# A change to a kernel

A Trainium2 kernel in Tile. Each change is traced through the code before it is run; then its result is given, and at the end why.

## The inputs

From the reference program:

~~~python
D_MODEL = 1024
BATCH = 1
SEQ = 512
DEPTH = 2
HEAD_DIM = 64
A_WIDTH = D_MODEL // 2
A_HEADS = A_WIDTH // HEAD_DIM
CHUNK = 128
B_WIDTH = D_MODEL // 2
CONV_WIDTH = 31
IN_WIDTH = 2 * A_WIDTH + 2 * B_WIDTH
ATTN_HEADS = D_MODEL // HEAD_DIM
DILATED_PATTERNS = ((128, 1), (512, 4), (2048, 16))
BLOCK = 128
ROPE_THETA = 10000.0
D_FF = 2816
FFN_CONV_WIDTH = 3
EPS = 1e-6
NEG = -1e30
NSA_Q_HEADS = 6
NSA_KV_HEADS = 2
NSA_HPG = NSA_Q_HEADS // NSA_KV_HEADS
NSA_WIDTH = NSA_Q_HEADS * HEAD_DIM
N_BRANCH = 3
NSA_KV_COLS = N_BRANCH * 2 * NSA_KV_HEADS * HEAD_DIM
CMP_BLOCK = 32
CMP_STRIDE = 16
CMP_HIDDEN = 64
SEL_BLOCK = 64
SEL_TOP_N = 16
WINDOW = 512
FORCE_SCORE = 1.0e4
GLA_HEADS = 6
GLA_DK = 32
GLA_DV = 64
GLA_WIDTH = GLA_HEADS * GLA_DV
GLA_GATE_RANK = 16
GLA_GATE_NORM = 16.0
GLA_CHUNK = 64
POOL_WINDOWS = (2, 4, 8, 16)
POOL_GROUPS = 4
POOL_GROUP = 64
POOL_WIDTH = POOL_GROUPS * POOL_GROUP
MIX_WIDTH = NSA_WIDTH + GLA_WIDTH + POOL_WIDTH
D_FF_2 = 4 * D_MODEL
def setup_inputs(seed=0):
    out = dict(first_inputs(seed))
    for name, value in second_inputs(seed + 1).items():
        if name != "x":
            out[name + "_2"] = value
    return out
def setup_inputs(seed=0):
    import zlib
    import numpy as np
    out = dict(_drawn_inputs(seed))
    spreads = {}
    factors = {'even_norm_g': 2.928,
     'even_b_in': 2.966,
     'even_v_ln_g': 8.0,
     'even_v_ln_b': 8.0,
     'even_b_s': 5.792,
     'even_conv_ln_g': 4.707,
     'even_conv_ln_b': 5.315,
     'odd_norm_g': 8.0,
     'ffn_norm_g': 2.909,
     'ffn_conv_b': 2.888,
     'cmp_pos_2': 22.687,
     'gla_b_gate_2': 8.0,
     'gla_norm_g_2': 23.32,
     'pool_scale_2': 22.406,
     'cmp_w1_2': 2.687}
    for name, (base, spread) in spreads.items():
        noise = np.random.default_rng([zlib.crc32(name.encode()), seed]).standard_normal(out[name].shape)
        drawn = base * np.exp(spread * noise) if base else spread * noise
        out[name] = jnp.asarray(drawn.astype(out[name].dtype))
    for name, factor in factors.items():
        out[name] = (out[name] * factor).astype(out[name].dtype)
    return out
~~~

## The kernel

This version passes the check below. Parts that the changes do not touch are left out, as marked.

~~~python
from collections import deque
from contextlib import ExitStack
import numpy as np
import concourse.bass as bass
import concourse.tile as tile
from concourse import mybir
from concourse._compat import with_exitstack
F32 = mybir.dt.float32
F32R = mybir.dt.float32r
AF = mybir.ActivationFunctionType
OP = mybir.AluOpType
S = 512
# ... lines 13 to 38 left out
    at = {}
# ... lines 40 to 62 left out
T_CMPK, T_CMPV, T_SLCK, T_WINK, T_Q, T_GQA, T_GKA, T_GB, T_PU, T_OG = 0, 1, 2, 3, 4, 7, 8, 9, 10, 12
# ... lines 64 to 80 left out
def _weights(inp):
    segs = []
    def add(name, w, pieces, per=8, order=None):
# ... lines 84 to 89 left out
        add(name, w, [piece(m, k) for m, k in mk], 8, order)
# ... lines 91 to 114 left out
    for l in range(2):
# ... lines 116 to 122 left out
        rows = sum([_r(t * 64, 64) + _r((3 + t) * 64, 64) for t in range(3)], []) + _r(384, 640)
# ... lines 124 to 134 left out
def _columns(inp):
# ... lines 136 to 160 left out
    for l in range(2):
        add(f"fw{l}", np.asarray(inp["ffn_conv_w"][l]).T.reshape(44, 128, 3).transpose(1, 0, 2).reshape(128, 132))
        add(f"fb{l}", cm(inp["ffn_conv_b"][l]))
        bg = np.asarray(inp["gla_b_gate_2"][l])
# ... lines 165 to 228 left out
def pack(inp):
# ... lines 230 to 239 left out
    rows = np.stack([inp["even_b_in"][0][512:1024], inp["even_v_ln_g"][0], inp["even_v_ln_b"][0]])
# ... lines 241 to 257 left out
        self.tiles = {}
# ... lines 259 to 294 left out
class Engine:
    def __init__(self, eng, name, clock):
        self.eng, self.name, self.clock = eng, name, clock
    def _cost(self, op, out, ins):
        n = out.free_size() if callable(out.free_size) else out.free_size
        if self.name == "PE":
# ... lines 301 to 303 left out
            rows = out.partition_size() if callable(out.partition_size) else out.partition_size
# ... lines 305 to 315 left out
    def __getattr__(self, op):
        fn = getattr(self.eng, op)
        def call(*a, **k):
            r = fn(*a, **k)
            if op == "dma_start":
                out = a[0]
                src = a[1]
# ... lines 323 to 325 left out
            aps = [x for x in a if hasattr(x, "free_size")] + [v for kk, v in k.items() if hasattr(v, "free_size") and kk != "accum_out"]
            outs = aps[:1] + ([k["accum_out"]] if k.get("accum_out") is not None else [])
# ... lines 328 to 331 left out
def tile_kernel(ctx, tc, aps, out, plan, where):
    nc = tc.nc
    clk = Clock()
    V, A, G, T = [Engine(e, n, clk) for e, n in ((nc.vector, "DVE"), (nc.scalar, "ACT"), (nc.gpsimd, "POOL"), (nc.tensor, "PE"))]
# ... lines 336 to 338 left out
    def f(ap):
        return ap.bitcast(F32)
# ... lines 341 to 350 left out
    rope_c, rope_s, mask = page("rope_c"), page("rope_s"), page("mask")
# ... lines 352 to 366 left out
    def fewer_pages(n):
        extra = lambda: [x for x in scr if not x[2]]
        no_extra.append(1)
# ... lines 370 to 400 left out
    def spawn(g):
        fast.append([g, clk.fin])
    def queue(g):
        wait.append([g, clk.fin])
    def later(fn, *deps):
# ... lines 406 to 409 left out
        fast.append([g(), max(clk.last(d) for d in deps)])
# ... lines 411 to 426 left out
    def pump():
        any_moved, moved = False, True
        while moved:
            with tc.high_priority(0):
                moved = step(fast)
            while wait and len(slow) < MAXSLOW[0]:
                slow.append(wait.popleft())
# ... lines 434 to 452 left out
    def take(n, dt=F32, base=False, spare=0):
        while not there(n + spare, base):
            yield
        return [new_page(dt, base) for _ in range(n)]
# ... lines 457 to 459 left out
    def give(*ps):
        for p in ps:
            s = slot.pop(id(p))[0]
            scr.append((*s[:3], clk.last(p)))
        order = sorted(scr, key=lambda s: s[3])
        scr.clear()
        scr.extend(order)
# ... lines 467 to 475 left out
    def bank_task(names):
        while not free_ring(names):
            yield
        return from_ring(free_ring(names))
# ... lines 480 to 482 left out
    def free_bank(b):
        rings[owner[id(b)]].append((b, clk.last(b)))
# ... lines 485 to 489 left out
    for name, width, per, n, order in plan:
        for i in order:
            uses.append((len(blocks) + i // per, i % per * width, width))
        for b in range(-(-n // per)):
            blocks.append((name, b, min(per, n - b * per) * width))
    last_use = {}
    for i, u in enumerate(uses):
        last_use[u[0]] = i
    wpos = {"dma": 0, "split": 0, "step": 0, "block": -1}
# ... lines 499 to 503 left out
    def w_split():
        i = wpos["split"]
# ... lines 506 to 511 left out
        A.copy(h, s)
        wpos["split"] += 1
        def low():
            lows.pop(i)
            V.tensor_tensor(wlo[i % NHI][:, :w], s, f(h), OP.subtract)
# ... lines 517 to 520 left out
    def w_next():
# ... lines 522 to 524 left out
        while wpos["split"] <= min(max(bi, wpos["block"]) + LS, len(blocks) - 1):
            i = wpos["split"]
# ... lines 527 to 534 left out
    def mm3(o, lh, ll, rh, rl, start, stop):
        T.matmul(o, lh, rh, start=start, stop=False, skip_group_check=True)
        T.matmul(o, lh, rl, start=False, stop=False, skip_group_check=True)
        T.matmul(o, ll, rh, start=False, stop=stop, skip_group_check=True)
    ORDERED = {"qk": "VA", "tc0": "V", "tc1": "V", "na0": "V", "na1": "V"}
    engine = dict(V=nc.vector, A=nc.scalar, G=nc.gpsimd, T=nc.tensor)
    region = []
    def part():
# ... lines 543 to 545 left out
        if n in ORDERED:
            region.append(tc.manual_schedule(engines={engine[e].engine for e in ORDERED[n]}))
# ... lines 548 to 550 left out
    HALF = (slice(0, 256), slice(256, 512))
    def dense_t(seq, xh, xl, flag, on_done, ring="D", share=False):
# ... lines 553 to 558 left out
        cnt, bank = {}, {}
        for m, k, h in seq:
# ... lines 561 to 567 left out
            cs = slice(0, 512) if h is None else HALF[h]
# ... lines 569 to 573 left out
    def dense_n(width, flag, on_done, ring="DPOS"):
        part()
        bk = [bank_now(ring) for _ in range(NT)]
        for k in range(8):
# ... lines 578 to 580 left out
            for t in range(NT):
                sl = slice(t * 128, (t + 1) * 128)
# ... lines 583 to 586 left out
    def split(h, l, src):
        A.copy(h, src)
        yield
        V.tensor_tensor(l, src, f(h), OP.subtract)
    def rms_part(tag, m, g, adder=None):
        XH[m], XL[m] = yield from take(2, F32R, True)
        A.activation(XH[m], X[m], AF.Identity, scale=g)
# ... lines 594 to 596 left out
        V.scalar_tensor_tensor(XL[m], X[m], g, f(XH[m]), OP.mult, OP.subtract)
# ... lines 598 to 601 left out
    def stats(b, c0, src, start, stop):
        for t in range(src.shape[-1] // 128):
            T.matmul(b[:, c0 + 2 * t:c0 + 2 * t + 2], src[:, t * 128:(t + 1) * 128], ones[:, :2],
                     start=start and t == 0, stop=stop,
                     skip_group_check=True)
    def spread(b, v):
        for t in range(v.shape[-1] // 2):
            T.matmul(b[:, t * 128:(t + 1) * 128], v[:, 2 * t:2 * t + 1].to_broadcast([128, 128]), ident, start=True, stop=True,
                     skip_group_check=True)
    def rms_rstd(tag, nat=False):
        yield from until(*[(tag, m) for m in range(8)])
        b = yield from bank_task("G")
        stats(b, 0, sqacc, True, True)
        yield
        A.activation(small[:, 0:8], b[:, 0:8], AF.Sqrt, scale=1.0 / D, bias=col("eps6"))
# ... lines 617 to 619 left out
        b = yield from bank_task("G")
        spread(b, small[:, 0:8])
        yield
        A.copy(rstd, b)
# ... lines 624 to 640 left out
    class Norm:
        def __init__(self, X, n, eps, key, cs, shared, rings, centred=True, inbank=False):
# ... lines 643 to 647 left out
            shared["users"].append(self)
# ... lines 649 to 652 left out
        def bank(self):
            s = self.sh
            if not s["asked"]:
                s["asked"] = True
                s["bank"] = yield from bank_task("G")
# ... lines 658 to 660 left out
        def sums(self, c, src, stop):
            stats(self.sh["bank"], self.c0 + c, src, self.sh["fresh"], stop)
            self.sh["fresh"] = False
        def first(self, m):
            self.early.append(m)
# ... lines 666 to 670 left out
            b = yield from bank_task(self.rings[0])
# ... lines 672 to 675 left out
            if not self.inbank:
# ... lines 677 to 679 left out
                A.copy(self.C, b[:, :self.w])
# ... lines 681 to 685 left out
        def less_centre(self, b, start=False):
            T.matmul(b, cmat, self.accr[:, :self.w], start=start, stop=True, skip_group_check=True)
# ... lines 688 to 746 left out
        def finish(self):
            self.moments()
            yield
            self.r = yield from bank_task(self.rings[0])
            spread(self.r, self.cols[3])
            if self.centred:
                self.nd = yield from bank_task(self.rings[1])
# ... lines 754 to 757 left out
        def moments(self):
# ... lines 759 to 761 left out
            if self.centred:
                V.tensor_scalar(dl, b[:, c0 + 8:c0 + 8 + nt], 1.0 / feats, None, OP.mult)
                V.tensor_tensor(va, dl, dl, OP.mult)
                V.scalar_tensor_tensor(va, b[:, c0 + 16:c0 + 16 + nt], 1.0 / feats, va, OP.mult, OP.subtract)
            else:
                V.tensor_scalar(va, b[:, c0 + 16:c0 + 16 + nt], 1.0 / feats, None, OP.mult)
            A.activation(rs, va, AF.Sqrt, bias=col(self.eps))
# ... lines 769 to 799 left out
    for i in range(WARM):
        T.matmul(b[:, 0:128], cmat, cmat, start=True, stop=True)
    free_bank(b)
    V.tensor_scalar(cmat, ones, -1.0 / 256, None, OP.mult)
    def even():
# ... lines 805 to 808 left out
        with tc.tile_pool(name="even", bufs=1) as ep:
# ... lines 810 to 815 left out
            with tc.issue_after(G.tensor_copy(small[:, 77:78], X[7][:, 0:1]).ins):
# ... lines 817 to 820 left out
                G.dma_start(mask, aps["tabs"][4])
                for h in range(8):
                    G.dma_start(bs[64 * (h % 2):64 * (h % 2) + 64, h // 2, :], aps["b_s"][h].partition_broadcast(64))
            C, U, VN, E = {}, {}, {}, {}
# ... lines 825 to 834 left out
            def zb_done(m, b):
                j, s = divmod(m, 2)
                def go():
# ... lines 838 to 843 left out
                    if s == 1:
                        A.activation(p, p, AF.Sigmoid, bias=col("b_in", 12 + j))
# ... lines 846 to 851 left out
            def conv(j):
# ... lines 853 to 855 left out
                for tap in range(31):
                    src, w = hp[j][:, 2 + tap:514 + tap], cst[:, w0 + tap:w0 + tap + 1]
                    if j == 0:
                        if tap == 0:
                            A.activation(c, src, AF.Identity, scale=w, bias=col("cb", j))
                        else:
                            t = ring[tap % 3]
                            A.activation(t, src, AF.Identity, scale=w)
                            G.tensor_tensor(c, c, t, OP.add)
                    elif tap == 0:
                        V.tensor_scalar(c, src, w, col("cb", j), OP.mult, OP.add)
                    else:
                        V.scalar_tensor_tensor(c, src, w, c, OP.mult, OP.add)
# ... lines 869 to 873 left out
            def conv_pe(j):
# ... lines 875 to 879 left out
                b = yield from bank_task("O")
                for n in range(7, -1, -1):
                    o = 28 - 4 * n
                    for g in range(4):
                        w = wd[2 * (j - 2) + g // 2]
                        c = 256 * (g % 2) + 32 * n
                        T.matmul(b[32 * g:32 * g + 32, o:512], w[:, c:c + 32], R[g][:, 0:512 - o], start=n == 7, stop=n == 0,
                                 skip_group_check=True, tile_position=(0, 32 * g))
# ... lines 888 to 890 left out
                A.activation(C[j], b, AF.Identity, bias=col("cb", j))
# ... lines 892 to 894 left out
            def conv_out():
                nm = Norm(C, 4, "eps6", "cln", slice(0, 512), new_shared(), "PO")
# ... lines 897 to 905 left out
                for j in range(4):
                    nm.apply(j)
                    A.activation(C[j], C[j], AF.Silu, scale=col("clg", j), bias=col("clb", j))
                    MH[4 + j], ML[4 + j] = yield from take(2, F32R)
                    yield from split(MH[4 + j], ML[4 + j], C[j])
# ... lines 911 to 913 left out
            def v_done(t, b):
                def go():
                    yield from until((tag, "rstd"))
                    p, = yield from take(1)
                    VN[t] = p
# ... lines 919 to 925 left out
                    A.activation(st[:, 0:1], st[:, 7:8], AF.Sqrt, bias=col("eps6"))
                    yield
                    V.reciprocal(st[:, 0:1], st[:, 0:1])
                    V.tensor_scalar(p, p, st[:, 6:7], st[:, 0:1], OP.subtract, OP.mult)
# ... lines 930 to 933 left out
            def u_done(j, b):
                def go():
# ... lines 936 to 938 left out
                    A.activation(p, p, AF.Gelu_apprx_tanh, bias=col("b_in", j))
                    yield
                    yield from until(*[("v", t) for t in range(NT)])
                    mb = yield from bank_task("S")
                    for c in range(NT):
                        for e in range(2):
                            h = 2 * j + e
                            T.matmul(mb[64 * e:64 * e + 64, c * 128:(c + 1) * 128], VN[c][:, h * 64:h * 64 + 64],
                                     ws[:, h * 128:(h + 1) * 128], start=True, stop=True, skip_group_check=True)
# ... lines 948 to 956 left out
                    yield from split(MH[j], ML[j], q)
# ... lines 958 to 969 left out
            drop(VN, MH, ML)
        for k in range(8):
            done.discard(("mix", k))
    def ffn(l, nxt, gname, nat):
        tag = f"f{l}"
        with tc.tile_pool(name=f"ffn{l}", bufs=1) as fp:
# ... lines 976 to 980 left out
            for gi, (a, b_) in enumerate(FG1):
                E = {}
                def up_done(m, b, a=a, E=E, gi=gi):
# ... lines 984 to 986 left out
                    def go():
# ... lines 988 to 994 left out
                        A.activation(c, u[:, 4:516], AF.Identity, scale=cst[:, w0 + 2:w0 + 3], bias=col(f"fb{l}", ch))
# ... lines 996 to 1003 left out
                        else:
# ... lines 1005 to 1008 left out
                            yield from split(MH[j], ML[j], c)
# ... lines 1010 to 1015 left out
                    drop(XH, XL)
                df = lambda k, h, gi=gi: (tag, gi, k)
                if gname is None and gi == len(FG1) - 1:
                    ev = norm_block(nxt, "fin_g", None, "eps6")
                    for seq in _seq_last(n):
                        dense_t(seq, MH, ML, df, ev)
                else:
# ... lines 1023 to 1051 stand in the diff
        T.matmul(O["bank"][e][:, c0:512], values, pt, start=O["first"][e], stop=O["left"] <= 2, skip_group_check=True)
        O["first"][e] = False
        O["left"] -= 1
    def open_out(O):
        if not O["asked"]:
            O["asked"] = True
            if O["turn"] is not None:
                yield from until(O["turn"])
            first = yield from bank_task("O")
            O["bank"] = first, (yield from bank_task("O"))
        while O["bank"] is None:
            yield
    def close_out(O, flag):
        while O["left"]:
# ... lines 1066 to 1068 left out
        for e in range(2):
            A.copy(o[ROWS[e]], O["bank"][e][ROWS[1 - e]])
        yield
        for e in range(2):
            V.tensor_tensor(o[ROWS[e]], O["bank"][e][ROWS[e]], o[ROWS[e]], OP.add)
            free_bank(O["bank"][e])
        yield
        yield from split(h, lo, o)
        give(o)
        done.add(flag)
        return h, lo
    SPARE = 4
    stat = [page(f"stat{i}", 32) for i in range(4)]
    units = [0]
    def parts(p, n):
# ... lines 1084 to 1090 stand in the diff
        P = [[pg[2 * e + 1][:, 384:512], pg[4][:, 256 * e:256 * e + 256], pg[2 * e + 1][:, 0:384], pg[2 * e]] for e in range(2)]
        st = [sv[:, 16 * e:16 * e + 16] for e in range(2)]
        rows = ROWS
# ... lines 1094 to 1113 stand in the diff
        for e in range(2):
            V.reciprocal(st[e][:, 12:16], st[e][:, 8:12])
            if gate is not None:
                V.tensor_tensor(st[e][:, 12:16], st[e][:, 12:16], gate(e), OP.mult)
            for i in (3, 2, 1, 0):
                G.tensor_scalar(P[e][i], P[e][i], st[e][:, 12 + i:13 + i], 0.0, OP.mult, OP.add)
        yield from open_out(O)
        left = [6]
        def values(grp, e, c, b):
            ph, pl = yield from take(2, F32R)
            A.copy(ph[:, :c], b[:, :c])
            yield
            V.tensor_tensor(pl[:, :c], b[:, :c], f(ph[:, :c]), OP.subtract)
            free_bank(b)
            yield
            for part in (ph, pl):
                c = 0
                for j in grp:
                    w = 512 - 128 * j
                    add_out(O, e, vsel(e, j), part[:, c:c + w], j * 128)
# ... lines 1134 to 1136 left out
        for grp in ((0,), (1, 3), (2,)):
            for e in range(2):
                while max(clk.last(pg[2 * e + 1]), clk.last(pg[2 * e])) > clk.now + LEAD:
                    yield
                b = yield from bank_task("PS")
                c = 0
                for j in grp:
                    for i in range(j, 4):
                        T.transpose(b[:, c:c + 128], P[e][i][:, j * 128:(j + 1) * 128], ident)
# ... lines 1146 to 1162 left out
    def odd(xp):
# ... lines 1164 to 1166 left out
        QK = {}
# ... lines 1168 to 1173 left out
        VN = {}
        pend = [0]
        def split_values(t, g, src, scale):
            pages = VN[t, 2 * g], VN[t, 2 * g + 1] = yield from take(2, F32R)
            views = [(src.rearrange("p (i a e c) -> p i a e c", i=2, a=2, e=2)[:, i, :, e], parts(pages[i], 2), e)
                     for i in range(2) for e in range(2)]
            for x, (hi, _), e in views:
                A.activation(hi[e], x, AF.Copy, scale=scale)
            yield
            for x, (hi, lo), e in views:
                V.scalar_tensor_tensor(lo.rearrange("p a (e c) -> p a e c", e=2)[:, :, e], x, scale, f(hi[e]),
                                       OP.mult, OP.subtract)
            done.add(("vo", t, g))
        def v_done(g):
            def ev(t, b):
                def go():
# ... lines 1190 to 1195 left out
                    raw, = yield from take(1)
                    A.activation(raw, b, AF.Copy, scale=r)
                    free_bank(b)
                    yield from until(("o", "mix", 3))
                    give(VN.pop((t, 0)), VN.pop((t, 1)))
                    yield from split_values(t, g, raw, 1.0)
                    give(raw)
# ... lines 1203 to 1215 stand in the diff
            def go():
                yield from until((tag, "tabs"))
                while pend[0] > PEND:
                    yield
# ... lines 1220 to 1229 stand in the diff
                    give(d)
                    pend[0] += 1
                    queue(heads(p))
            spawn(go())
        xf = lambda k, h: (tag, k)
        for g in range(2):
# ... lines 1236 to 1241 left out
        drop(VN)
        fewer_pages(NEXTRA)
    def layer2(l, lp):
        tag = f"h{l}"
        cw1 = lp.tile([128, 2, 1024], F32, name="cw1")
        cw2 = lp.tile([64, 128], F32, name="cw2")
        cpos = lp.tile([128, 32], F32, name="cpos")
        wg2 = lp.tile([16, 256], F32, name="wg2")
        pw = lp.tile([128, 256], F32, name="pw")
# ... lines 1251 to 1259 left out
        G.dma_start(rope_c, aps["tabs"][2])
        G.dma_start(rope_s, aps["tabs"][3])
        G.dma_start(mask, aps["tabs"][5])
        scanm = rstd
        G.dma_start(scanm, aps["tabs"][6])
        nat = lp.tile([128, 4, 48], F32, name="nat")
# ... lines 1266 to 1272 stand in the diff
        NV, GV = grab(4, F32R), grab(4)
        mixf = lambda k, h=0: (tag, "mix", k)
        MIXH, MIXL = MH, ML
        def na_done(t, b):
            def go():
                hi, lo = parts(NV[t], 2)
                src = b[:, 0:256].rearrange("p (a e c) -> p a e c", a=2, e=2)
                for e in range(2):
                    A.copy(hi[e], src[:, :, e])
                A.copy(nat[:, t, 18:34], b[:, 274:290])
# ... lines 1283 to 1285 left out
                for e in range(2):
                    V.tensor_tensor(lo[:, :, e], src[:, :, e], f(hi[e]), OP.subtract)
# ... lines 1288 to 1290 left out
        def nb_done(t, b):
            def go():
                A.copy(GV[t][:, 0:384], b[:, 0:384])
# ... lines 1294 to 1299 left out
        def gla_gates():
            yield from until(*[(tag, "na", t) for t in range(4)])
            b = yield from bank_task("G")
            for t in range(4):
                T.transpose(b[0:16, 128 * t:128 * t + 128], nat[:, t, 18:34], ident)
            lr, = yield from take(1)
            yield
            A.copy(lr[0:16, :], b[0:16, :])
            free_bank(b)
            zen = []
            for hf in range(2):
                z, e, n = yield from take(3)
                zen.append((z, e, n))
                b = yield from bank_task("G")
                T.matmul(b, wg2[:, 128 * hf:128 * hf + 128], lr[0:16, :], start=True, stop=True)
                yield
                bg = col(f"bg{'AB'[hf]}{l}")
                A.activation(e, b, AF.Abs, bias=bg)
                V.tensor_scalar(n, b, bg, 0.0, OP.add, OP.min)
                free_bank(b)
            for z, e, n in zen:
                A.activation(e, e, AF.Exp, scale=-1.0)
            for z, e, n in zen:
                A.activation(e, e, AF.Ln, bias=1.0)
            for z, e, n in zen:
                yield
                V.tensor_tensor(n, n, e, OP.subtract)
                V.tensor_tensor_scan(z, scanm, n, 0.0, OP.mult, OP.add)
                z3 = z.rearrange("p (c t) -> p c t", c=8)
                V.tensor_tensor(n.rearrange("p (c t) -> p c t", c=8), z3[:, :, 63:64].to_broadcast([128, 8, 64]), z3, OP.subtract)
            yield
            for hf, (z, e, n) in enumerate(zen):
                A.activation(n, n, AF.Exp, scale=1.0 / 16.0)
                A.activation(e, z, AF.Exp, scale=1.0 / 16.0 if hf == 0 else col("sgn"))
                V.tensor_copy(decay[:, hf, :], e[:, 63:512:64])
                if hf == 0:
                    A.activation(z, z, AF.Exp, scale=-1.0 / 16.0)
# ... lines 1337 to 1359 left out
        def gla_main():
            yield from until(*[(tag, "gla", m) for m in (T_GQA, T_GKA, T_GB)])
            yield from until(*[(tag, "gv", t) for t in range(4)])
            for t in range(4):
                b = yield from bank_task("G")
                T.transpose(b[:, 0:128], GL["kA"][:, 128 * t:128 * t + 128], ident)
                T.transpose(b[:, 128:192], GL["kB"][64:128, 128 * t:128 * t + 128], ident[64:128, 64:128])
                yield
                for hf in range(2):
                    hs = slice(64 * hf, 64 * hf + 64)
                    A.copy(kend[hs, 2 * t + hf, :], b[hs, 0:192])
                free_bank(b)
            sA, sB = yield from take(2)
            for n, (s, heads, r) in enumerate(((sA, (0, 1, 2, 3), 128), (sB, (4, 5), 64))):
                b = yield from bank_task("G")
                b4 = b.rearrange("p (c v) -> p c v", c=8)
                for c in range(7):
                    for i, h in enumerate(heads):
                        T.matmul(b4[32 * i:32 * i + 32, c, :], kend[:, c, 32 * h:32 * h + 32],
                                 GV[c // 2][:, 64 * h:64 * h + 64], start=True, stop=True,
                                 skip_group_check=True, tile_position=(0, 32 * i))
                yield
                for c in range(7):
                    dst = s[0:r, 64 * c + 64:64 * c + 128]
                    if c == 0:
                        V.tensor_copy(dst, b4[0:r, c, :])
                    else:
                        V.scalar_tensor_tensor(dst, s[0:r, 64 * c:64 * c + 64], decay[0:r, n, c:c + 1], b4[0:r, c, :],
# ... lines 1388 to 1390 left out
            for p in range(3):
                hq = [(GL["qA"], GL["iA"], sA, slice(32 * h, 32 * h + 32)) if h < 4 else
                      (GL["qB"], GL["kB"], sB, slice(32 * (h - 4), 32 * (h - 4) + 32)) for h in (2 * p, 2 * p + 1)]
                at = yield from take(2)
                for e in range(2):
                    q, kk, s, hr = hq[e]
                    b = yield from bank_task("G")
                    for t in range(4):
                        ck = slice(128 * t, 128 * t + 128)
                        T.matmul(b[:, ck], kk[hr, ck], q[hr, ck], start=True, stop=True, skip_group_check=True,
# ... lines 1401 to 1407 left out
                b = yield from bank_task("G")
                for t in range(4):
                    for e in range(2):
                        h = 2 * p + e
                        T.matmul(b[64 * e:64 * e + 64, 128 * t:128 * t + 128], GV[t][:, 64 * h:64 * h + 64],
                                 at[e][:, 128 * t:128 * t + 128], start=t == 0, stop=False, skip_group_check=True,
                                 tile_position=(0, 64 * e))
                for c in range(1, 8):
                    for e in range(2):
                        q, kk, s, hr = hq[e]
                        T.matmul(b[64 * e:64 * e + 64, 64 * c:64 * c + 64], s[hr, 64 * c:64 * c + 64],
                                 q[hr, 64 * c:64 * c + 64], start=False, stop=c == 7,
                                 skip_group_check=True, tile_position=(hr.start, 64 * e))
# ... lines 1421 to 1428 left out
                b = yield from bank_task("G")
                for t in range(4):
                    T.matmul(b[:, 2 * t:2 * t + 2], sq[:, 128 * t:128 * t + 128], bones, start=t == 0, stop=t == 3,
                             skip_group_check=True)
                A.activation(st, b[:, 0:8], AF.Sqrt, scale=1.0 / 64.0, bias=col("eps6"))
# ... lines 1434 to 1436 left out
                b = yield from bank_task("G")
                for t in range(4):
                    for e in range(2):
                        T.matmul(b[64 * e:64 * e + 64, 128 * t:128 * t + 128],
                                 st[:, 2 * t + e:2 * t + e + 1].to_broadcast([128, 64]), ident, start=True, stop=True,
                                 skip_group_check=True, tile_position=(0, 64 * e))
# ... lines 1443 to 1446 left out
                yield from split(MIXH[3 + p], MIXL[3 + p], o)
# ... lines 1448 to 1460 left out
        def pu_in(i, b):
            def go():
                if i:
                    yield from until((tag, "pu", i - 1))
                u, s, s2 = [lp.tile([128, 528], F32, name=f"pl{i}{n}", tag=f"pl{n}") for n in range(3)]
                for z in (u, s, s2):
                    G.memset(z[:, 0:16], 0.0)
                A.copy(u[:, 16:528], b)
                free_bank(b)
                yield
                hl = slice(64, 128)
# ... lines 1472 to 1484 left out
                V.scalar_tensor_tensor(p, w[:, 16:528], col("iw", i), u[:, 16:528], OP.mult, OP.subtract)
                ic = cst[:, where["ic"] + 16 * i:where["ic"] + 16 * i + 16]
                V.tensor_tensor(p[:, 0:16], w[:, 16:32], ic, OP.mult)
                V.tensor_tensor(p[:, 0:16], p[:, 0:16], u[:, 16:32], OP.subtract)
                done.add((tag, "pu", i))
                yield
                bb = yield from bank_task("G")
                T.matmul(bb, pw[:, 128 * i:128 * i + 128], p, start=True, stop=True)
                yield
                A.activation(p, bb, AF.Copy, scale=col(f"ps{l}", i))
# ... lines 1495 to 1497 left out
                yield from split(MIXH[6 + i], MIXL[6 + i], p)
# ... lines 1499 to 1501 left out
        NS = {}
        def compress(s, t2):
            g16 = yield from take(2)
            gt = [p.rearrange("p (r g n) -> p r g n", r=8, g=2) for p in g16]
            for g in range(2):
                for hf in range(2):
                    src = t2[g][:, 16 * hf:16 * hf + 496].rearrange("p (n r two) -> p r n two", n=31, two=2)[:, :, :, 0]
                    V.tensor_tensor(gt[hf][:, :, g, 0:31], src,
# ... lines 1510 to 1512 left out
            b = yield from bank_task("G")
            for rr in range(16):
                T.matmul(b[0:64, 0:62].rearrange("p (g n) -> p g n", g=2), cw1[:, s, 64 * rr:64 * rr + 64],
# ... lines 1516 to 1520 left out
            V.memset(hid[0:64, 0:64], 0.0)
            A.activation(h2[:, :, 0:31], b[0:64, 0:62].rearrange("p (g n) -> p g n", g=2), AF.Gelu_apprx_tanh)
            free_bank(b)
            yield
            b = yield from bank_task("G")
            if s == 0:
# ... lines 1527 to 1536 stand in the diff
                             skip_group_check=True)
                yield
                for g in range(2):
                    A.copy(vcb[32 * g:32 * g + 31, 192 * g:192 * g + 64], b[0:31, 64 * g:64 * g + 64])
                yield
                for g in range(2):
                    V.tensor_tensor(vcb[32 * g:32 * g + 31, 64 + 64 * g:128 + 64 * g], b[0:31, 64 * g:64 * g + 64],
                                    f(vcb[32 * g:32 * g + 31, 192 * g:192 * g + 64]), OP.subtract)
# ... lines 1545 to 1547 left out
        def kv_in(m, b):
            def go():
                if m == T_CMPV:
                    src = b
                else:
                    d, t = yield from take(2)
                    yield from rope(b, rope_c, rope_s, shuf, d, t)
                    src = d
                yield
                if m in (T_CMPK, T_CMPV):
                    t2 = yield from take(2)
                    for g in range(2):
                        A.copy(t2[g][0:64, :], src[64 * g:64 * g + 64, :])
                        A.copy(t2[g][64:128, 0:511], src[64 * g:64 * g + 64, 1:512])
                        V.memset(t2[g][64:128, 511:512], 0.0)
                    if m == T_CMPV:
                        free_bank(b)
                    else:
                        give(src)
# ... lines 1567 to 1573 stand in the diff
                        if t:
                            queue(nsa(t))
                        for br in range(2):
                            queue(unit(t, br))
                        if not t:
# ... lines 1579 to 1585 stand in the diff
        def gates(t, g, br):
            return nat[:, :, (g * 9 + t * 3 + br)]
        def nsa(t):
            q, O = NS[T_Q + t], NS["O", t]
# ... lines 1590 to 1599 stand in the diff
            p3 = pc[:, 0:256].rearrange("p (i g n) -> p i g n", i=4, g=2)
            for g in range(2):
                V.tensor_tensor(p3[:, :, g, :], b4[g][:, :, 0], mcmp, OP.add)
                V.tensor_tensor(p3[:, :, g, :], b4[g][:, :, 1], p3[:, :, g, :], OP.add)
            free_bank(b)
            f3 = pc[:, 0:256].rearrange("p (x n) -> p x n", x=8)
            mx, tm, sm = pc[:, 256:264], pc[:, 264:272], pc[:, 272:280]
            V.tensor_reduce(mx, f3, mybir.AxisListType.X, OP.max)
            V.tensor_scalar(tm, mx, -0.1 * BIG, None, OP.is_gt)
            V.tensor_tensor(mx, mx, tm, OP.mult)
            V.tensor_tensor(f3, f3, mx.unsqueeze(2).to_broadcast([128, 8, 32]), OP.subtract)
            yield
            A.activation(pc[:, 0:256], pc[:, 0:256], AF.Exp, scale=0.125)
            yield
# ... lines 1614 to 1621 left out
            b = yield from bank_task("P")
            for i in range(4):
                T.transpose(b[0:64, 128 * i:128 * i + 128], pc[:, 64 * i:64 * i + 64], ident)
            yield
            A.copy(ph[0:64, :], b[0:64, :])
            yield
            V.tensor_tensor(pl[0:64, :], b[0:64, :], f(ph[0:64, :]), OP.subtract)
            free_bank(b)
            yield
            yield from open_out(O)
            for e in range(2):
                for part in (ph, pl):
                    add_out(O, e, vcb[:, 128 * e:128 * e + 128], part[0:64, :])
            give(pc, ph, pl)
# ... lines 1636 to 1642 stand in the diff
            MIXH[t], MIXL[t] = yield from close_out(O, mixf(t))
            give(*NS[T_Q + t])
        def t_done(m, b):
            if m in (T_GQA, T_GKA, T_GB):
                gla_in(m, b)
            elif m in (T_PU, T_PU + 1):
                pu_in(m - T_PU, b)
# ... lines 1650 to 1655 left out
        dense_n(290, xf, na_done)
        spawn(gla_gates())
        dense_t(SEQ_T2A[1], XH, XL, xf, t_done)
        dense_n(384, xf, nb_done)
        dense_t(SEQ_T2B, XH, XL, xf, t_done)
        drop(XH, XL)
        dense_t(SEQ_OUT2[0], MIXH, MIXL, mixf, add_part(ALPHA))
# ... lines 1663 to 1669 stand in the diff
        nms = [Norm(X, 8, key, (tag, h), HALF[h], sh, ("PO", "SS")[h], bname is not None, inbank) for h in range(2)]
        def fin(h):
            nm, cs = nms[h], HALF[h]
            yield from until(((tag, h), "ready"))
            left = [8]
            def operand(m):
                x = X[m][:, cs]
                bias = {} if bname is None else dict(bias=col(bname, m))
                if to_out:
                    A.activation(x, x, AF.Identity, scale=col(gname, m), **bias)
# ... lines 1680 to 1684 left out
                A.activation(XH[m][:, cs], x, AF.Identity, scale=col(gname, m), **bias)
# ... lines 1686 to 1688 left out
                V.tensor_tensor(XL[m][:, cs], x, f(XH[m][:, cs]), OP.subtract)
# ... lines 1690 to 1704 left out
        def ev(m, b, h=None):
            def go():
# ... lines 1707 to 1712 left out
                cs = slice(0, 512) if h is None else HALF[h]
                V.tensor_tensor(X[m][:, cs], X[m][:, cs], b[:, cs], OP.add)
                free_bank(b)
                if inbank and m == h == 0:
                    A.activation(small[:, 79:80], X[0][:, 0:1], AF.Sqrt, bias=col(key), scale=0.0)
# ... lines 1718 to 1736 left out
    def mlp2(l, nxt):
        tag = f"m{l}"
        for gi, (a, b_) in enumerate(FG2):
            def up_done(j, b, gi=gi):
                def go():
# ... lines 1742 to 1748 left out
                    yield from split(MH[j], ML[j], c)
# ... lines 1750 to 1765 left out
    with tc.tile_pool(name="odd", bufs=1) as xp:
        odd(xp)
    ffn(1, "h0", None, False)
    for l in range(2):
        with tc.tile_pool(name=f"l2{l}", bufs=1) as lp:
            layer2(l, lp)
# ... lines 1772 to 1775 left out
def kernel(**inputs):
# ... lines 1777 to 1792 left out
    return _np.ascontiguousarray(_np.asarray(y).reshape(D, S).T.reshape(1, S, D))
~~~

## The check

Each version is built for the chip and then run in the instruction-level simulator with its race detector on. The run must end, and the outputs must be finite and agree with the reference within bounds. A version can fail by a data race, a semaphore race, a deadlock, NaN or inf, wrong values, a read of memory that it has not written, or a refusal by the build. The simulator fills memory that was never written with NaN and refuses most reads of bytes that still belong to an earlier tile. Tile gives a tile its slot at its first write; tiles of one tag take their slots in the order in which the code first writes them, while other ready work may be reordered; a deadlock over slots is found when the kernel is built.

## Change 1, to the kernel above

~~~diff
--- before.py
+++ after.py
@@ -1023,29 +1023,10 @@
                     dense_t(_seq_down(n), MH, ML, df, residual(nxt, gname, gi == len(FG1) - 1, nat))
                 drop(MH, ML)
     ROWS = [slice(0, 64), slice(64, 128)]
-    def stack_q(src):
-        q = yield from take(2, F32R)
-        for e in range(2):
-            A.copy(q[e][ROWS[e]], src[ROWS[e]])
-        yield
-        for e in range(2):
-            V.tensor_tensor(q[e][ROWS[1 - e]], src[ROWS[e]], f(q[e][ROWS[e]]), OP.subtract)
-        yield
-        return q
-    def stack_k(src):
-        kh = yield from take(2, F32R)
-        kl = yield from take(2, F32R)
-        for e in range(2):
-            A.copy(kh[e][ROWS[e]], src[ROWS[e]])
-        yield
-        for e in range(2):
-            V.tensor_tensor(kl[e][ROWS[e]], src[ROWS[e]], f(kh[e][ROWS[e]]), OP.subtract)
-            A.copy(kh[e][ROWS[1 - e]], src[ROWS[e]])
-        yield
-        for e in range(2):
-            A.copy(kl[e][ROWS[1 - e]], f(kl[e][ROWS[e]]))
-        yield
-        return kh, kl
+    def halves(src):
+        h, l = yield from take(2, F32R)
+        yield from split(h, l, src)
+        return h, l
     def new_out(n, turn):
         return dict(bank=None, asked=False, first=[True, True], left=n, turn=turn)
     def add_out(O, e, values, pt, c0=0):
@@ -1084,7 +1065,7 @@
         v = p.rearrange("p (a b) -> p a b", b=256)[:, 0:n]
         hi = [v[:, :, 192 * e:192 * e + 64] for e in range(2)]
         return hi, v[:, :, 64:192]
-    def attention(q, kh, kl, vsel, scale, gate, O):
+    def attention(q, k, vsel, scale, gate, O):
         pg = yield from take(5, spare=SPARE)
         sv = stat[units[0] % len(stat)]
         units[0] += 1
@@ -1094,20 +1075,22 @@
         exps = [0]
         def soft(e, i):
             s = st[e]
-            A.activation(P[e][i], P[e][i], AF.Exp, bias=s[:, 4 + i:5 + i], scale=scale, accum_out=s[:, 8 + i:9 + i])
+            A.activation(P[e][i], P[e][i], AF.Exp, bias=s[:, 4 + i:5 + i], scale=-1.0, accum_out=s[:, 8 + i:9 + i])
             yield
             exps[0] += 1
+        (qh, ql), (kh, kl) = q, k
         for i in (3, 2, 1, 0):
             w = (i + 1) * 128
+            b = []
             for e in range(2):
-                b = yield from bank_task("SP")
-                qi = q[e][:, i * 128:(i + 1) * 128]
-                T.matmul(b[:, :w], qi, kh[e][:, :w], start=True, stop=False)
-                T.matmul(b[:, :w], qi, kl[e][:, :w], start=False, stop=True)
+                b.append((yield from bank_task("SP")))
+            for n, (x, y) in enumerate(((qh, kh), (qh, kl), (ql, kh))):
+                for e in range(2):
+                    T.matmul(b[e][:, :w], x[rows[e], i * 128:(i + 1) * 128], y[rows[e], :w], start=n == 0, stop=n == 2)
+            for e in range(2):
                 s = st[e]
-                V.tensor_tensor_reduce(P[e][i], b[:, :w], mask[:, 512 - w:], 1.0, -3.0e38, OP.add, OP.max, s[:, i:i + 1])
-                free_bank(b)
-                V.tensor_scalar(s[:, 4 + i:5 + i], s[:, i:i + 1], -scale, None, OP.mult)
+                V.tensor_tensor_reduce(P[e][i], b[e][:, :w], mask[:, 512 - w:], -scale, 3.0e38, OP.add, OP.min, s[:, 4 + i:5 + i])
+                free_bank(b[e])
                 spawn(soft(e, i))
         while exps[0] < 8:
             yield
@@ -1203,13 +1186,13 @@
                 spawn(go())
             return ev
         def heads(p):
-            q, (kh, kl) = QK[p]
+            q, k = QK[p]
             g, c = divmod(p, 2)
             yield from until(*[("vo", t, g // 2) for t in range(4)])
             O = new_out(16, ("o", "mix", p - 1) if p else None)
-            yield from attention(q, kh, kl, lambda e, j: VN[j, g][:, 256 * c + 128 * e:256 * c + 128 * e + 128], 0.125, None, O)
+            yield from attention(q, k, lambda e, j: VN[j, g][:, 256 * c + 128 * e:256 * c + 128 * e + 128], 0.125, None, O)
             pend[0] -= 1
-            give(*q, *kh, *kl)
+            give(*q, *k)
             MH[p], ML[p] = yield from close_out(O, ("o", "mix", p))
         def qk_done(m, b):
             p, s = divmod(m, 2)
@@ -1220,10 +1203,10 @@
                 d, t = yield from take(2)
                 yield from rope(b, rope_c, rope_s, shuf, d, t)
                 if s == 0:
-                    QK[p] = [(yield from stack_q(d))]
+                    QK[p] = [(yield from halves(d))]
                     give(d)
                 else:
-                    k = yield from stack_k(d)
+                    k = yield from halves(d)
                     while p not in QK:
                         yield
                     QK[p].append(k)
@@ -1266,7 +1249,7 @@
         kend = lp.tile([128, 8, 192], F32, name="kend")
         G.memset(kend, 0.0)
         decay = lp.tile([128, 2, 8], F32, name="decay")
-        kct = lp.tile([128, 2, 2, 32], F32R, name="kct")
+        kct = lp.tile([128, 2, 32], F32R, name="kct")
         vcb = lp.tile([64, 256], F32R, name="vcb")
         V.memset(f(vcb), 0.0)
         shuf = _r(8, 8) + _r(0, 8) + _r(16, 16)
@@ -1527,10 +1510,11 @@
                 T.matmul(b[0:64, 0:64], cw2[:, 0:64], hid[0:64, 0:64], start=True, stop=True)
                 yield
                 bg = b[0:64, 0:64].rearrange("p (g n) -> p g n", g=2)
-                for r in ROWS:
-                    A.copy(kct[r, 0], bg)
-                V.tensor_tensor(kct[0:64, 1], bg, f(kct[0:64, 0]), OP.subtract)
-                A.copy(kct[64:128, 1], f(kct[0:64, 1]))
+                for g, r in enumerate(ROWS):
+                    A.copy(kct[r, 0], bg[:, g])
+                yield
+                for g, r in enumerate(ROWS):
+                    V.tensor_tensor(kct[r, 1], bg[:, g], f(kct[r, 0]), OP.subtract)
             else:
                 for g in range(2):
                     T.matmul(b[0:31, 64 * g:64 * g + 64], hid[0:64, 32 * g:32 * g + 31], cw2[:, 64:128], start=True, stop=True,
@@ -1567,7 +1551,7 @@
                     spawn(compress(0 if m == T_CMPK else 1, t2))
                 else:
                     if m >= T_Q:
-                        NS[m] = yield from stack_q(src)
+                        NS[m] = yield from halves(src)
                         t = m - T_Q
                         NS["O", t] = new_out(36, mixf(t - 1) if t else None)
                         spawn(finish(t))
@@ -1579,7 +1563,7 @@
                             queue(nsa(t))
                         done.add((tag, "kv", m))
                     else:
-                        NS[m] = yield from stack_k(src)
+                        NS[m] = yield from halves(src)
                         done.add((tag, "kv", m))
                     give(src)
             spawn(go())
@@ -1590,10 +1574,11 @@
             yield from until((tag, "cmp", 0), (tag, "cmp", 1), *[(tag, "na", tt) for tt in range(4)])
             b = yield from bank_task("G")
             b4 = [b[:, 256 * g:256 * g + 256].rearrange("p (i w n) -> p i w n", i=4, w=2) for g in range(2)]
-            for g in range(2):
-                for i in range(4):
-                    T.matmul(b4[g][:, i], q[g][:, 128 * i:128 * i + 128], kct[:, :, g, :], start=g == 0 and i == 0, stop=True,
-                             skip_group_check=True)
+            for i in range(4):
+                for g, r in enumerate(ROWS):
+                    qs = slice(128 * i, 128 * i + 128)
+                    T.matmul(b4[g][:, i], q[0][r, qs], kct[r], start=g == 0 and i == 0, stop=False, skip_group_check=True)
+                    T.matmul(b4[g][:, i, 0], q[1][r, qs], kct[r, 0], start=False, stop=True, skip_group_check=True)
             pc, = yield from take(1)
             ph, pl = yield from take(2, F32R)
             yield
@@ -1636,7 +1621,7 @@
         def unit(t, br):
             O = NS["O", t]
             yield from until((tag, "kv", (T_SLCK, T_WINK)[br]), *[(tag, "na", tt) for tt in range(4)])
-            yield from attention(NS[T_Q + t], *NS[(T_SLCK, T_WINK)[br]], lambda e, j: NV[j][:, 256 * br + 128 * e:256 * br + 128 * e + 128],
+            yield from attention(NS[T_Q + t], NS[(T_SLCK, T_WINK)[br]], lambda e, j: NV[j][:, 256 * br + 128 * e:256 * br + 128 * e + 128],
                                  0.125, lambda e: gates(t, e, 1 + br), O)
         def finish(t):
             O = NS["O", t]
@@ -1663,7 +1648,7 @@
         dense_t(SEQ_OUT2[1], MIXH, MIXL, mixf, norm_block(f"m{l}", f"ln1_g{l}", f"ln1_b{l}", "eps5", inbank=True))
         drop(MH, ML)
         for m in (T_SLCK, T_WINK):
-            give(*NS[m][0], *NS[m][1])
+            give(*NS[m])
         give(*NV, *GV)
     def norm_block(tag, gname, bname, key, to_out=False, inbank=False):
         sh = new_shared()
~~~

### Trace

1. The hunks, in order.
- `stack_q` and `stack_k` give way to `halves`: two F32R pages (hi, lo), with head e on partitions `ROWS[e]` of both.
- `attention(q, k, ...)`: signature only.
- `soft` and the score loop: Exp scale becomes -1.0; two "SP" banks per trip; three matmuls per head with 64 contracted rows; the reduce becomes a min with scale `-scale` into `s[:, 4 + i]`.
- `heads`: unpacks and gives two plus two pages.
- `qk_done`: calls `halves`.
- `kct`: shape [128, 2, 32].
- `compress`, s == 0: group g of `bg` goes to `kct[ROWS[g]]`.
- `kv_in`: `halves` for q and for k.
- `nsa`: matmuls into one "G" bank now read operands on `ROWS[g]`.
- `unit` and the final `give`: follow the new page counts.

2. `halves`. `split` does `A.copy(h, src)` and then `V.tensor_tensor(l, src, f(h), OP.subtract)` on all 128 partitions. Both pages are fully written before `return h, l`, and both SBUF inputs start at partition 0. `give(d)` and `give(src)` stand after the generator returns, so the source page outlives its last read. Pages per head pair drop from 6 to 4, and `give(*q, *k)`, `give(*NS[m])` and `give(*NS[T_Q + t])` return exactly those. The removed functions held only two `take` waits more; no flag went with them.

3. Score matmuls in `attention`. Trip i = 3 has w = 512 and issues, in order: n = 0 (e = 0, 1; start), n = 1, n = 2 (stop). Head 0 uses `x[0:64, 384:512]` and `y[0:64, :512]`; head 1 uses partitions 64:128. Do two row tiles write one bank? `b.append((yield from bank_task("SP")))` runs once per e, and `from_ring` hands out a bank that returns only at `free_bank(b[e])`. So e = 0 and e = 1 hold different banks, and each bank has one group opened by `start=n == 0`. Trips i = 2, 1, 0 (w = 384, 256, 128) repeat this. When a freed bank comes back to the other head, the reduce that read it lies between the two writes, and Tile orders that read on both sides.

4. Holding one bank while asking for a second. Two attention units could each hold one bank and wait. The sizes of rings S and P are among the lines left out, so this cannot be counted. Other holders of these rings (`values`, `nsa` with "P") free their bank without asking for a second one. The point stays open as a possibility only.

5. The arithmetic. The old product was (qh + ql)(kh + kl); the new one drops ql·kl, a product of two rounding remainders, the same term that `mm3` drops. If the scale argument multiplies the sum, P = -0.125·(score + mask), and the min from 3.0e38 gives -0.125·max. Then Exp(-1·P + min) = exp(0.125·(score + mask − max)), which equals the old value. A masked entry becomes large and positive and its Exp is 0. Whether the scale reaches the written P as well as the accumulator is something the Trainium skill does not say. `s[:, 4 + i]` is written by the reduce before `spawn(soft(e, i))` reads it, and `s[:, i]` is no longer read.

6. `kct`. `bg` is `b[0:64, 0:64]` seen as [64, 2, 32]. For g = 0, `kct[0:64, 0]` takes `bg[:, 0]`; for g = 1, `kct[64:128, 0]` takes `bg[:, 1]`. The subtract fills `kct[r, 1]` for both. All 128 × 2 × 32 elements are written. Each subtract has one PSUM input and one SBUF input, so two SBUF inputs in different quadrants do not arise. `nsa` reads after `until((tag, "cmp", 0), ...)`.

7. `nsa`, flags and values. `b4[0]` covers columns 0:256 and `b4[1]` columns 256:512 of the same bank `b`. The sequence:
- i = 0, g = 0: columns 0:64, start; then columns 0:32, accumulate.
- i = 0, g = 1: columns 256:320, no start; then 256:288.
- i = 2, g = 0: 128:192 and 128:160; g = 1: 384:448 and 384:416.
- i = 3, g = 1: 448:512, then 448:480.

The output has 128 partitions, so the single start clears the written-bits of the whole bank on all four quadrants. Each later first matmul finds clear bits and overwrites, and each second one finds set bits and adds. The w = 0 half holds qh·kh + ql·kh and the w = 1 half qh·kl; the two adds into `p3` sum them. The values close, given ordered writes.

8. `nsa`, the tile positions. Are those writes ordered? `q[0][r, qs]` and `kct[r]` start at partition 0 for g = 0 and at partition 64 for g = 1, each with 64 rows. The Trainium skill, "TensorE: Matmul & The Clock Gate", states that the row position follows the operands' start partition and that matmuls on distinct row groups run concurrently, starting a few nanoseconds apart. So g = 0 is row tile 0 and g = 1 is row tile 64. In the passing code `q[g][:, ...]` and `kct[:, :, g, :]` spanned all 128 partitions, a single tile.

Both tiles now write bank `b`, on partitions 0:128, so on the same quadrants. The second matmul of (i = 0, g = 0) is followed directly by the first of (i = 0, g = 1). No other engine touches the bank between them, and no yield or wait is printed inside the loop. Tile gives two TensorE instructions queue order only. Matmuls start and end in order, but that does not keep them from overlapping. The Trainium skill, "PSUM — Partial Sum Buffer", states that two TensorE writes from different row tiles of one tiling mode into one bank and quadrant collide: an error at four or more fp32 columns per matmul, and different addresses in the bank do not help. These matmuls write 32 and 64 columns. The pair recurs at every switch of g, seven times per call. `skip_group_check=True` adds no ordering.

9. Is there a counter-case in the passing code? In `gla_main` the loop `for c in range(1, 8)` uses `tile_position=(hr.start, 64 * e)` into one bank, but the two row tiles write partitions 0:64 and 64:128, different quadrants. The two transposes into `b[:, 0:128]` and `b[:, 128:192]` pair a full 128-row operand with a 64-row one whose rows overlap it. Neither is the case of step 8, where disjoint row tiles share both bank and quadrants.

10. The remaining call sites. `unit` passes `NS[...]` as the pair `(kh, kl)`, which `attention` unpacks. `QK[p]` is `[q, k]` after the append. SBUF use shrinks.

11. Weighing. Steps 2, 3, 6 and 7 close on printed lines. The bank wait of step 4 and the scale semantics of step 5 are open but unsupported by any printed line. The fault of step 8 holds on every schedule, since it depends only on TensorE instructions that have only queue order between them, and it is met in the first `nsa` call of `layer2(0)`, before outputs are compared. The forecast is a PSUM bank conflict between the two row tiles writing `b` in `nsa`.

Verdict before the run: it fails with a data race (chance of passing: 17 in 100).

### Result

The version failed with a data race.

~~~text
PsumBankConflict: PSUM bank conflict (core 0): PE WRITE(bank7_94) and the earlier PE WRITE(bank7_94) both use PSUM bank 7, partitions 0-31, and nothing orders them: the earlier instruction is PE instruction #5576 and engine PE is only synchronized with PE instructions through #5562. PSUM collision: two Tensor Engine matmuls from different row tiles (stationary operands at SBUF partitions 0 and 64, tiling mode 64x128) write the same PSUM bank quadrant (partitions 0-127 and 0-127) without ordering. The PE array runs different row tiles of one tiling mode concurrently; on trn2 this is NRT error 1004 (PSUM_COLLISION) at 4 or more fp32 columns per matmul and silently wrong sums at 1-2 columns.
Prior Instruction I-8714 :  PE Matmult out=[dt.float32@bank7_94_set:[[512, 128], [1, 32]]] in=[dt.float32r@kct_8201_set:[[64, 64], [1, 32]], dt.float32r@pt628_8507_set:[[512, 64], [1, 128]]] start_tensor_calc=False stop_tensor_calc=True tile_size=(64, 128) tile_position=(0, 0) 
Current Instruction I-8715 :  PE Matmult out=[dt.float32@bank7_94_set+256:[[512, 128], [1, 64]]] in=[dt.float32r@kct_8201_set+4096:[[64, 64], [1, 64]], dt.float32r@pt627_8506_set+32768:[[512, 64], [1, 128]]] start_tensor_calc=False stop_tensor_calc=False tile_size=(64, 128) tile_position=(64, 0) 
~~~

## Trying a fix

Step 8 found it: I-8714 is the `kct[r, 0]` matmul of g = 0, I-8715 the first of g = 1, row tiles 0 and 64, both in bank 7. A repair needs one row tile; zeroed foreign halves in `kct` supply it without a second bank.

~~~diff
--- before.py
+++ after.py
@@ -1250,5 +1250,6 @@
         G.memset(kend, 0.0)
         decay = lp.tile([128, 2, 8], F32, name="decay")
-        kct = lp.tile([128, 2, 32], F32R, name="kct")
+        kct = lp.tile([128, 2, 2, 32], F32R, name="kct")
+        V.memset(f(kct), 0.0)
         vcb = lp.tile([64, 256], F32R, name="vcb")
         V.memset(f(vcb), 0.0)
@@ -1512,8 +1513,8 @@
                 bg = b[0:64, 0:64].rearrange("p (g n) -> p g n", g=2)
                 for g, r in enumerate(ROWS):
-                    A.copy(kct[r, 0], bg[:, g])
+                    A.copy(kct[r, 0, g], bg[:, g])
                 yield
                 for g, r in enumerate(ROWS):
-                    V.tensor_tensor(kct[r, 1], bg[:, g], f(kct[r, 0]), OP.subtract)
+                    V.tensor_tensor(kct[r, 1, g], bg[:, g], f(kct[r, 0, g]), OP.subtract)
             else:
                 for g in range(2):
@@ -1576,8 +1577,8 @@
             b4 = [b[:, 256 * g:256 * g + 256].rearrange("p (i w n) -> p i w n", i=4, w=2) for g in range(2)]
             for i in range(4):
-                for g, r in enumerate(ROWS):
+                for g in range(2):
                     qs = slice(128 * i, 128 * i + 128)
-                    T.matmul(b4[g][:, i], q[0][r, qs], kct[r], start=g == 0 and i == 0, stop=False, skip_group_check=True)
-                    T.matmul(b4[g][:, i, 0], q[1][r, qs], kct[r, 0], start=False, stop=True, skip_group_check=True)
+                    T.matmul(b4[g][:, i], q[0][:, qs], kct[:, :, g], start=g == 0 and i == 0, stop=False, skip_group_check=True)
+                    T.matmul(b4[g][:, i, 0], q[1][:, qs], kct[:, 0, g], start=False, stop=True, skip_group_check=True)
             pc, = yield from take(1)
             ph, pl = yield from take(2, F32R)
~~~

All sixteen score matmuls of `nsa` now contract 128 rows in one row tile, so queue order suffices. The other head's rows meet zeros from the memset, and both `q` pages are fully written, so values stay as traced. `kct` returns to 512 bytes per partition, its size before the change; no bank request is added. The remaining risk is a hidden fault in the bounds, chiefly the negative scale of the min reduce, which weighs little. Chance of passing: 86 in 100.

The patched version passed the check.

The run confirms that one row tile per `nsa` bank ends the conflict; the patched version was not run on a chip. The patch cures the fault with the single bank and start kept. It gives up the halved `kct` and, in `nsa`, the 64-row contraction with any overlap of the two heads. The memset and the new indexing were run only together. One row tile is not the only repair, as the try has it: a bank for each head, or a wait between matmuls of different row tiles, would also meet the rule. `attention` needs no like mend, since its heads hold different banks.

## Why change 1 failed

The rule that decides the case is in the Trainium skill, "PSUM — Partial Sum Buffer": different row tiles of one tiling mode may not write one bank and quadrant unordered, even at disjoint columns, and a chip raises an error or sums wrongly. Before the change, `q[g][:, ...]` and `kct[:, :, g, :]` spanned 128 partitions, so every pair in this loop shared one row tile and queue order was enough.

The trace in hindsight. The forecast was right, and step 8 decided it. Step 4 is false in "Other holders of these rings ... free their bank without asking for a second one": `Norm.finish` takes `self.r` and then `self.nd`, both from S when the rings are "SS" and the norm is centred, and `dense_n` takes NT banks from "DPOS". Step 4 left the bank wait open for want of the ring sizes, and step 5 left the reduce's scale open. The patched version keeps both constructs and passed. That settles the bank wait, which is a loop in `bank_task` that runs while the kernel is built, and it settles the scale for the simulator only. That the pair lies in the first `nsa` call of `layer2(0)` is likely; the message does not name the call.

To carry over. When a change slices matmul operands from 128 partitions down to different row tiles, such as 0:64 and 64:128, list the row tile, the bank and the output quadrants of the matmuls that have only queue order between them. Two row tiles of one tiling mode that write the same quadrants of one bank need a wait or an explicit drain between their writes, or separate banks, each with its own start flag, or outputs in different quadrants, or must become one row tile again, for instance by zero rows in one operand; disjoint columns of one bank are not enough.
